# A change to a kernel

A Trainium2 kernel in raw Bass. Each change is traced through the code before it is run; then its result is given, and at the end why.

## The inputs

From the reference program:

~~~python
D_MODEL = 1024
BATCH = 1
SEQ = 256
DEPTH = 2
HEAD_DIM = 64
N_HEADS = D_MODEL // HEAD_DIM
SB_HEADS = N_HEADS // 4
DIL_HEADS = N_HEADS - SB_HEADS
DIL_PATTERNS = ((128, 1), (512, 4), (2048, 16))
DIL_GROUP_HEADS = DIL_HEADS // len(DIL_PATTERNS)
OUT_WIDTH = (SB_HEADS + DIL_GROUP_HEADS) * HEAD_DIM
BLOCK = 128
N_BUCKETS = 32
MAX_DISTANCE = 2048
D_FF = 2816
RWKV_HEAD = 64
RWKV_HEADS = D_MODEL // RWKV_HEAD
D_DECAY_LORA = 64
D_AAA_LORA = 64
D_GATE_LORA = 160
NORM_EPS = 1e-6
GN_EPS = 64e-5
NEG_INF = -1e30
N_EVEN = (DEPTH + 1) // 2
N_ODD = DEPTH // 2
D_PLE = 256
D_POOL = 512
D_CONV = D_MODEL - D_POOL
POOL_WINDOWS = (2, 4, 8, 16)
N_POOL_GROUPS = len(POOL_WINDOWS)
POOL_GROUP_DIM = D_POOL // N_POOL_GROUPS
CONV_WIDTH = 31
D_IN_PROJ = D_POOL + 2 * D_CONV
D_FF_DENSE = 2816
N_EXPERTS = 8
TOP_K = 2
D_FF_EXPERT = 3584
N_DENSE = (DEPTH + 1) // 2
N_MOE = DEPTH // 2
DEEPNORM_ALPHA = (2.0 * DEPTH) ** 0.25
DEEPNORM_BETA = (8.0 * DEPTH) ** -0.25
def setup_inputs(seed=0):
    out = dict(first_inputs(seed))
    for name, value in second_inputs(seed + 1).items():
        if name != "x":
            out[name + "_2"] = value
    return out
def setup_inputs(seed=0):
    import zlib
    import numpy as np
    out = dict(_drawn_inputs(seed))
    spreads = {}
    factors = {'attn_q_norm': 7.901,
     'attn_k_norm': 7.716,
     'rw_w1': 8.0,
     'rw_w2': 8.0,
     'rw_a2': 2.903,
     'rw_kk': 80.579,
     'rw_lnx_b': 8.0,
     'pool_scale_2': 23.347,
     'conv_b_2': 6.582,
     'conv_ln_g_2': 27.573,
     'conv_ln_b_2': 29.994}
    for name, (base, spread) in spreads.items():
        noise = np.random.default_rng([zlib.crc32(name.encode()), seed]).standard_normal(out[name].shape)
        drawn = base * np.exp(spread * noise) if base else spread * noise
        out[name] = __import__('jax').numpy.asarray(drawn.astype(out[name].dtype))
    for name, factor in factors.items():
        out[name] = (out[name] * factor).astype(out[name].dtype)
    return out
~~~

## The kernel

This version passes the check below. Parts that the changes do not touch are left out, as marked.

~~~python
from contextlib import ExitStack
import numpy as np
import concourse.bass as bass
from concourse import mybir
F32 = mybir.dt.float32
F32R = mybir.dt.float32r
ALU = mybir.AluOpType
ACT = mybir.ActivationFunctionType
AX_X = mybir.AxisListType.X
P = 128
D = 1024
T = 256
KT = D // P
TT = T // P
# ... lines 15 to 19 left out
HEAD = 64
# ... lines 21 to 23 left out
N_GROUPS = len(DIL_PATTERNS)
# ... lines 25 to 29 left out
RW_CHUNK = 64
# ... lines 31 to 36 left out
ALPHA = 4.0 ** 0.25
ARENA = 23296
RAW_SLOTS = 3
MORE_SLOTS = 2
MORE_RAW_AT = 9 * KT * T
AFTER_MIXES = {("rw_wo", 3): ("rw_wv", 3, 4), ("ffn_w_gate", 33): ("rw_wk", 3, 7), ("ffn_w_up", 33): ("rw_wr", 3, 8)}
# ... lines 43 to 49 stand in the diff
    ("attn_q_norm", 1), ("attn_k_norm", 1), ("pool_scale_2", 8), ("conv_w_2", 2 * CONV_WIDTH * 4),
    ("conv_b_2", 8), ("conv_ln_g_2", 8), ("conv_ln_b_2", 8), ("ln1_g_2", 16), ("ln1_b_2", 16),
    ("ln2_g_2", 16), ("ln2_b_2", 16), ("router_w_2", KT * N_EXPERTS),
]
PARAM_AT = {}
N_PARAM = 0
# ... lines 56 to 67 left out
N_LOGIT = P + 2 * P
def constant_arrays():
    row, col = np.arange(P)[:, None], np.arange(P)[None, :]
    c = np.zeros((P, N_CONST), np.float32)
    def put(name, value):
        at = CONST_AT[name]
# ... lines 74 to 84 left out
    put("restart", (np.arange(T)[None, :] % RW_CHUNK) != 0)
    before = (row < col).astype(np.float32)
    stick = np.concatenate([before, np.ones((P, P), np.float32), before], axis=1)
    dil = []
    for tile in range(TT):
        keys = np.arange(P * (tile + 1))[None, :]
        dist = tile * P + row - keys
        for window, r in DIL_PATTERNS:
            ok = (dist >= 0) & (dist <= window) & (dist % r == 0)
# ... lines 94 to 104 stand in the diff
    pick = np.zeros((N_EXPERTS, N_EXPERTS, P), np.float32)
    pick[np.arange(N_EXPERTS), np.arange(N_EXPERTS), :] = 1.0
    return {"consts": c, "stick_mask": stick, "dilated_mask": dil, "rwkv_masks": rw,
            "moe_tables": np.concatenate([(row < col).astype(np.float32), np.broadcast_to(col, (P, P)).astype(np.float32)],
                                         axis=1),
            "inverse_count": np.ascontiguousarray(count), "expert_rows": pick.reshape(N_EXPERTS, -1)}
def bucket_of_distance():
    d = np.arange(T)
    large = 16 + (np.log(np.maximum(d, 1) / 16.0) / np.log(MAX_DISTANCE / 16.0) * 16).astype(np.int64)
# ... lines 114 to 116 left out
    def several(name, first, n, split=True):
# ... lines 118 to 159 left out
    def step(self, name):
        self.count += 1
        if self.counted:
            assert self.value[name] == self.count, (name, self.value[name], self.count)
        else:
            assert name not in self.value, name
            self.value[name] = self.count
        return self.semaphore, 1
    def at(self, name):
        return self.semaphore, self.value[name] if self.counted else 1
# ... lines 170 to 183 left out
class Kernel:
    def __init__(self, nc, ctx, dram, out):
# ... lines 186 to 191 left out
        def track(name):
            self.tracks.append(Track(sem(name)))
# ... lines 194 to 205 left out
        hidden_hi, self.hidden_scratch = sb_rounded("hidden_hi", 4 * T)
        self.hidden = hidden_hi, sb("hidden_lo", 4 * T, F32R)
        self.x = sb("x_T", KT * T)
        at = nc.sbuf_base
        self.xn = sb("normed_T", KT * T)
        other_hi = nc.alloc_sbuf_tensor_at("other_source_hi", [P, KT * T], F32R, offset=at)
        at = nc.sbuf_base
        self.sq = sb("squares", KT * T)
        self.other_source = other_hi, nc.alloc_sbuf_tensor_at("other_source_lo", [P, KT * T], F32R, offset=at)
        self.arena_at = nc.sbuf_base
        self.arena = sb("arena", ARENA)
# ... lines 217 to 223 left out
        self.bank = [ctx.enter_context(nc.psum_tensor(f"bank{i}", [P, 512], F32)) for i in range(8)]
# ... lines 225 to 244 left out
        self.pair_mm = [track(f"pair{i}_products_done") for i in range(PAIRS)]
        self.pair_act = [track(f"pair{i}_scalar_done") for i in range(PAIRS)]
        self.pair_dve = [track(f"pair{i}_vector_done") for i in range(PAIRS)]
        self.pair_pool = [track(f"pair{i}_gpsimd_done") for i in range(PAIRS)]
# ... lines 249 to 272 left out
        first = min(n for n, (name, _, _) in enumerate(self.stream) if name.startswith("exp_"))
        self.first_wide = first
        turn = [RAW_SLOTS + i for i in range(MORE_SLOTS)] + [(first - len(AFTER_MIXES) + i) % RAW_SLOTS for i in range(RAW_SLOTS)]
        self.slot, self.landing, self.before = [], [], []
# ... lines 277 to 297 left out
    def col(self, name, i=0):
        return self.param[:, PARAM_AT[name] + i:PARAM_AT[name] + i + 1]
    def con(self, name):
        at = CONST_AT[name]
# ... lines 302 to 307 left out
        at = slice((j % HALVES) * HALF, (j % HALVES + 1) * HALF)
        return self.w_hi[:, at], self.w_lo[:, at]
    def taken(self, name, i, part=1):
# ... lines 311 to 314 left out
    n, part = k.halves[j]
    return k.raw_slots[k.slot[n]][:, part * HALF:(part + 1) * HALF]
def ahead(k, name, i, part, done, most=HALVES):
    n = k.unit[name, i]
    if part is None:
        before = [j for j, (m, _) in enumerate(k.halves) if m < n]
# ... lines 321 to 326 left out
def split_hi(k, name, i, part=None, most=HALVES):
    for j in ahead(k, name, i, part, k.hi_done, most):
# ... lines 329 to 334 left out
        k.act.copy(k.weights(j)[0], raw_half(k, j)).then_inc(k.w_hi_ready, 1)
        k.hi_done = j + 1
def split_lo(k, name, i, part=None, most=HALVES):
# ... lines 338 to 345 left out
def mm(k, dst, lhsT, rhs, start, stop, shared=False):
    return k.pe.matmul(dst, lhsT, rhs, start=start, stop=stop, skip_group_check=shared)
def mm3(k, dst, w, at, src, src_at, start, stop, shared, moving_weights=False):
    for i, (a, b) in enumerate(((0, 0), (0, 1), (1, 0))):
        lhsT, rhs = (src[b][:, src_at], w[a][:, at]) if moving_weights else (w[a][:, at], src[b][:, src_at])
        ins = mm(k, dst, lhsT, rhs, start and i == 0, stop and i == 2, shared)
    return ins
def source_hi(k, fill, i, piece, width=T, src_hi=None):
    src_hi = src_hi or k.src_hi
    k.act.copy(blk(k.source[0], i, width), piece).then_inc(*src_hi.step((fill, i)))
def source_lo(k, fill, i, piece, width=T, src_hi=None, src=None):
# ... lines 357 to 362 left out
def squares_scalar(k, f, z, n_k, ready):
    for i in range(n_k):
        ready(i)
        k.act.activation(blk(k.sq, i), blk(z, i), ACT.Square).then_inc(*k.norm_roots.step((f, "square", i)))
# ... lines 367 to 369 left out
        ins = mm(k, k.bank[bank][:, 0:T], k.con("ones"), blk(k.sq, i), i == 0, i == n_k - 1)
# ... lines 371 to 387 left out
        ins = mm(k, k.bank[bank][:, 0:T], k.con("ones"), blk(z, i), i == 0, i == n_k - 1)
# ... lines 389 to 449 left out
def ffn_tensor(k, f, tr, names, first, n, late=False):
    gate_name, up_name, down_name = names
    for i in range(n):
        banks = unit_banks(k, i)
        for part, name in ((0, gate_name), (1, up_name)):
# ... lines 455 to 471 left out
        if late and i == 0:
            k.pe.wait_ge(k.consts_landed, 16)
            k.pe.wait_ge(*k.square_sum.at((f, 1)))
            mm(k, k.bank[7][:, 0:T], k.con("ones"), blk(k.sq, 0), True, True).then_inc(*k.norm_sums.step((f, "square")))
# ... lines 476 to 492 left out
def ffn_scalar(k, f, tr, names, first, n, late=False):
    gate_name, up_name, down_name = names
    def silus(i):
        for b in range(2):
            piece = blk(k.act_buf, 2 * (i % 2) + b)
            k.act.wait_ge(*tr.hidden.at((f, i, b, "gate" if late else "gate_sum")))
            k.act.activation(piece, piece, ACT.Silu).then_inc(*tr.gates.step((f, i, b, "silu")))
    def low(i, b, tile, part):
        bank = unit_banks(k, i)[b][part]
        k.act.copy(blk(tile, 2 * (i % 2) + b), bank[:, T:2 * T]).then_inc(*tr.gates.step((f, i, b, ("gate", "up")[part])))
# ... lines 503 to 527 left out
def ffn_vector(k, f, tr, names, first, n, late=False):
# ... lines 529 to 533 left out
    def total(i, b, tile, part, name):
        piece = blk(tile, 2 * (i % 2) + b)
# ... lines 536 to 538 left out
    for i in range(n):
# ... lines 540 to 556 left out
        for b in range(2):
            j = 2 * (i % 2) + b
            piece = blk(k.act_buf, j)
# ... lines 560 to 588 left out
EXPERT_UNITS = D_FF_EXPERT // CHUNK
# ... lines 590 to 633 left out
def project_tensor(k, name, i, bank, fill=None, tokens_first=False, between=None):
# ... lines 635 to 665 left out
        at = 3 * A
# ... lines 667 to 676 left out
        self.slot = [self.work[:, 8 * T + i * cols:8 * T + (i + 1) * cols] for i in range(4)]
# ... lines 678 to 736 left out
    for tt in range(TT):
# ... lines 738 to 747 left out
    at = slice((MERGED_AT + 2 * u + s) * T, (MERGED_AT + 2 * u + s + 1) * T)
    for c in blocks:
        ins = mm3(k, k.bank[OUT_BANKS[c // 2]][:, (c % 2) * T:(c % 2 + 1) * T], k.weights(j), slice(c * P, (c + 1) * P),
                  k.source, at, u == 0 and s == 0 and c % 2 == 0, u == 1 and s == 1, True)
# ... lines 752 to 756 left out
    bank = k.bank[SUMS_BANK]
    k.pe.wait_ge(*k.square_sum.at(("attn", 1)))
    mm(k, bank[:, 0:T], k.con("ones"), blk(k.sq, 0), True, True)
    for tt in range(TT):
        ins = mm(k, bank[:, T + tt:T + tt + 1], k.sq[:, tt * P:(tt + 1) * P], k.con("ones")[:, 0:1], True, True)
    ins.then_inc(*k.norm_sums.step(("attn", "square")))
def stick_scores_tensor(k, a, h):
    rows, block, bank = slice(HEAD * (h % 2), HEAD * (h % 2) + HEAD), h // 2, k.bank[h]
# ... lines 765 to 771 left out
    bank, plus, between = k.bank[h], a.slot[h][:, N_LOGIT:2 * N_LOGIT], a.slot[h][:, 2 * N_LOGIT:3 * N_LOGIT]
# ... lines 773 to 779 left out
    rows, bank, wt = slice(HEAD * (h % 2), HEAD * (h % 2) + HEAD), k.bank[h], a.slot[h][:, 3 * N_LOGIT:4 * N_LOGIT]
# ... lines 781 to 790 left out
    for tt in (1, 0):
# ... lines 792 to 802 left out
def dilated_turn_tensor(k, a, j):
    for tt in (1, 0):
        n, lw = N_GROUPS * (tt + 1), a.task(j, tt)[:, 0:N_GROUPS * T]
        k.pe.wait_ge(*k.at_dve.at(("share", j, tt)))
        for p in range(n):
            ins = k.pe.transpose(task_banks(k, j, tt)[p // 4][:, p % 4 * P:(p % 4 + 1) * P], lw[:, p * P:(p + 1) * P],
                                 k.con("ident"))
            if p in (3, n - 1):
                ins.then_inc(*k.at_mm.step(("turned", j, tt, p // 4)))
def dilated_values_tensor(k, a, j):
    rows = slice(HEAD * (j % 2), HEAD * (j % 2) + HEAD)
    for tt in (1, 0):
        n, pt = N_GROUPS * (tt + 1), a.task(j, tt)[:, N_GROUPS * T:2 * N_GROUPS * T]
        k.pe.wait_ge(*k.at_act.at(("turned", j, tt, (n - 1) // 4)))
# ... lines 817 to 848 left out
        bank = k.bank[unit_bank(i)]
# ... lines 850 to 898 left out
        for tt in (1, 0):
# ... lines 900 to 908 left out
def dilated_exp_scalar(k, a, j):
    for tt in (1, 0):
        width, w4 = N_GROUPS * P * (tt + 1), a.task(j, tt)
        small = w4[:, 2 * N_GROUPS * T:2 * N_GROUPS * T + 4]
        k.act.wait_ge(*k.at_dve.at(("least", j, tt)))
        k.act.activation(w4[:, 0:width], w4[:, 0:width], ACT.Exp, bias=small[:, 1:2], scale=1.0,
                         accum_out=small[:, 2:3]).then_inc(*k.at_act.step(("exp", j, tt)))
def dilated_turn_scalar(k, a, j):
    for tt in (1, 0):
        n, pt = N_GROUPS * (tt + 1), a.task(j, tt)[:, N_GROUPS * T:2 * N_GROUPS * T]
        for p0 in range(0, n, 4):
            m = min(4, n - p0)
            k.act.wait_ge(*k.at_mm.at(("turned", j, tt, p0 // 4)))
            k.act.copy(pt[:, p0 * P:(p0 + m) * P], task_banks(k, j, tt)[p0 // 4][:, 0:m * P])\
                .then_inc(*k.at_act.step(("turned", j, tt, p0 // 4)))
def attention_vector(k):
# ... lines 925 to 985 left out
    for c in range(KT):
# ... lines 987 to 991 left out
        k.dve.scalar_tensor_tensor(blk(k.x, c), k.bank[OUT_BANKS[c // 2]][:, (c % 2) * T:(c % 2 + 1) * T], 1.0, blk(k.x, c),
                                   ALU.mult, ALU.add).then_inc(*k.x_added.step(("attn", c)))
def dilated_logits_vector(k, a, j):
    for tt in (1, 0):
# ... lines 996 to 998 left out
        small = w4[:, 2 * N_GROUPS * T:2 * N_GROUPS * T + 4]
# ... lines 1000 to 1007 left out
        k.dve.tensor_reduce(small[:, 0:1], w4[:, 0:width], AX_X, ALU.max).then_inc(*k.at_dve.step(("most", j, tt)))
        k.dve.wait_ge(*k.at_dve.at(("most", j, tt)))
        k.dve.tensor_scalar(small[:, 1:2], small[:, 0:1], -1.0, None, ALU.mult).then_inc(*k.at_dve.step(("least", j, tt)))
def dilated_share_vector(k, a, j):
    for tt in (1, 0):
        width, w4 = N_GROUPS * P * (tt + 1), a.task(j, tt)
        small = w4[:, 2 * N_GROUPS * T:2 * N_GROUPS * T + 4]
        k.dve.wait_ge(*k.at_act.at(("exp", j, tt)))
        k.dve.reciprocal(small[:, 3:4], small[:, 2:3]).then_inc(*k.at_dve.step(("inverse", j, tt)))
# ... lines 1017 to 1019 left out
def attention_gpsimd(k):
# ... lines 1021 to 1025 left out
    for i in range(GROUP_HEADS * N_GROUPS):
        piece, masked = (blk(tile, n, N_LOGIT) for tile, n in ((a.bias, i), (a.dmask, i % N_GROUPS)))
        k.pool.wait_ge(k.w_read, 20 + 3 * i)
        ins = k.pool.tensor_tensor(piece, piece, masked, ALU.add)
# ... lines 1030 to 1032 left out
    for u in range(3, 9):
# ... lines 1034 to 1036 left out
        k.pool.tensor_tensor(square, square, least, ALU.add).then_inc(*k.at_pool.step(("squares", u)))
class RwkvTiles:
    def __init__(self, k):
        A = KT * T
        self.ld, self.r, self.kx, self.a = (k.arena[:, i * A:(i + 1) * A] for i in range(4))
        self.g = k.arena[:, 5 * A:6 * A]
        self.xx = self.bonus = k.arena[:, 6 * A:7 * A]
        self.VN = k.arena[:, 10 * A:11 * A]
        self.xm = {MIX_W: self.VN, MIX_A: self.g, MIX_K: k.arena[:, 7 * A:8 * A], MIX_G: self.VN,
                   MIX_R: k.arena[:, 8 * A:9 * A], MIX_V: k.arena[:, 4 * A:5 * A]}
        at = 9 * A
        self.lora = k.arena[:, at:at + 4 * T]
        at += 4 * T
        self.WC = k.arena[:, at:at + KT * T // RW_CHUNK]
        at += KT * T // RW_CHUNK
# ... lines 1052 to 1058 stand in the diff
        self.homes = [(w[:, 0:A], w[:, A:2 * A]) for w in (k.w_hi_scratch[:, :], k.w_lo_scratch[:, :])]
        self.ar = k.arena[:, 0:2 * A].rearrange("p (w x) -> p w x", w=2)
MIX_R, MIX_W, MIX_K, MIX_V, MIX_A, MIX_G = range(6)
PAIRS = 2
UNITS = KT // PAIRS
ROUNDS = 26
# ... lines 1065 to 1078 left out
        earlier = RW_USES[n - 4]
# ... lines 1080 to 1092 left out
def rwkv_project_tensor(k, t, use, name, u, which):
    w = k.raw_unit(name, u)
    k.pe.wait_ge(*k.landed(k.unit[name, u]))
    bank = claim_bank(k, (use, u))
    for j in range(2):
        for kt in range(KT):
# ... lines 1099 to 1107 left out
    bank = claim_bank(k, ("norm", u))
    for i in range(2 * TT):
        ins = mm(k, bank[:, 2 * i:2 * i + 2], t.kk2[:, i * P:(i + 1) * P], k.con("head_ones")[:, 0:P:HEAD], True, True)
# ... lines 1111 to 1113 left out
    bank = claim_bank(k, ("inv", u))
    for i in range(2 * TT):
        ins = mm(k, bank[:, i * P:(i + 1) * P], t.tmp[:, i * P:(i + 1) * P], k.con("ident"), True, True)
# ... lines 1117 to 1119 left out
    bank = claim_bank(k, ("bonus", u))
    for j in range(2):
        ins = mm(k, bank[:, j * T:(j + 1) * T], k.con("head_ones"), blk(t.tmp, j), True, True)
    ins.then_inc(*k.rw_mm.step(("bonus", u)))
def turn_values_tensor(k, t, u):
    bank = claim_bank(k, ("turn", u))
# ... lines 1126 to 1136 left out
        bank = claim_bank(k, ("gate", c // 2))
# ... lines 1138 to 1149 left out
    for kt in blocks:
# ... lines 1151 to 1157 left out
def dense_tensor(k, t, p):
    u = p + 1
    if u < UNITS:
        keys = rwkv_project_tensor(k, t, "K", "rw_wk", u, MIX_K)
# ... lines 1162 to 1181 left out
def rwkv_tensor(k):
# ... lines 1183 to 1188 left out
        for kt in range(KT):
# ... lines 1190 to 1216 left out
    for p in range(UNITS):
        pairs = [pair_tensor(k, t, PAIRS * p + i, i) for i in range(PAIRS)]
        dense = dense_tensor(k, t, p)
# ... lines 1220 to 1228 left out
def values_scalar(k, t, u):
# ... lines 1230 to 1232 left out
    k.act.copy(t.v[u % 2], use_bank(k, ("V", u))[:, :]).then_inc(*k.rw_act.step(("V", u)))
def turned_scalar(k, t, u):
    k.act.wait_ge(*k.rw_mm.at(("turn", u)))
    k.act.copy(unit_of(t.VN, u), use_bank(k, ("turn", u))[:, :]).then_inc(*k.rw_act.step(("turn", u)))
def keys_scalar(k, t, u):
    k.act.wait_ge(*k.raw_taken.at(("rw_wk", u)))
    k.act.copy(unit_of(t.kx, u), use_bank(k, ("K", u))[:, :]).then_inc(*k.rw_act.step(("K", u)))
# ... lines 1240 to 1245 left out
def rate_scalar(k, t, u):
    k.act.wait_ge(*k.raw_taken.at(("rw_wr", u)))
    k.act.copy(unit_of(t.r, u), use_bank(k, ("R", u))[:, :]).then_inc(*k.rw_act.step(("R", u)))
def gate_scalar(k, t, c):
    k.act.wait_ge(*(k.raw_taken.at(("gate_out", 0)) if c == 3 else k.rw_mm.at(("gate", c))))
    k.act.copy(unit_of(t.g, c), use_bank(k, ("gate", c))[:, :]).then_inc(*k.rw_act.step(("gate", c)))
def rwkv_scalar(k):
# ... lines 1253 to 1255 left out
    k.act.dma_start(t.masks, k.dram["rwkv_masks"]).then_inc(k.rw_masks_landed, 16)
# ... lines 1257 to 1309 left out
        ins = dve.tensor_scalar(blk(t.kk, j), blk(t.kx, 2 * u + j), k.col("rw_kk", 2 * u + j), None, ALU.mult)
    ins.then_inc(*ve.step(("kk", u)))
def key_rate_vector(k, t, u):
    dve, ve = k.dve, k.rw_pre_dve
    for j in range(2):
        ins = dve.tensor_scalar(blk(t.tmp, j), blk(t.a, 2 * u + j), -1.0, k.col("rw_ka", 2 * u + j), ALU.add, ALU.mult)
    ins.then_inc(*ve.step(("ka", u)))
    dve.wait_ge(*ve.at(("ka", u)))
    dve.scalar_tensor_tensor(unit_of(t.kx, u), t.tmp, 1.0, unit_of(t.kx, u), ALU.add, ALU.mult).then_inc(*ve.step(("k", u)))
# ... lines 1319 to 1348 left out
        ins = dve.scalar_tensor_tensor(blk(t.tmp, j), blk(t.r, c), k.col("rw_rk", c), blk(t.kx, c), ALU.mult, ALU.mult)
# ... lines 1350 to 1363 left out
def rwkv_vector(k):
# ... lines 1365 to 1373 left out
    def mixed(which):
        for kt in range(KT):
            dve.scalar_tensor_tensor(blk(t.xm[which], kt), blk(t.xx, kt), k.col("rw_mix", which * KT + kt),
                                     blk(k.xn, kt), ALU.mult, ALU.add).then_inc(*k.rw_dve.step((which, kt)))
# ... lines 1378 to 1396 left out
    for step in (key_inverse_vector, key_scaled_vector, decayed_vector, rate_key_vector, rate_grown_vector, key_shrunk_vector):
# ... lines 1398 to 1416 left out
def rwkv_gpsimd(k):
# ... lines 1418 to 1421 left out
    k.pool.memset(k.hidden_scratch[:, :], 0.0).then_inc(*k.rw_zeroed.step("zeros"))
    k.pool.wait_ge(k.rw_masks_landed, 16)
    for kt in range(0, KT, PAIRS):
# ... lines 1425 to 1429 left out
N_MAT = 2 * TT
C = RW_CHUNK
QUADRANTS = ((0, 0), (1, 1), (0, 1), (1, 0))
def half_columns(z, size, which):
    return z.rearrange("p (q w b) -> p q w b", w=2, b=size)[:, :, which, :]
def dense(z, size):
    return z.rearrange("p (q b) -> p q b", b=size)
def part(i):
    return slice(i * HEAD, (i + 1) * HEAD)
class PairTiles:
    def __init__(self, k, t, kt, slot):
        first, second = t.homes[slot]
        self.sc_cols = first[:, 0:4 * N_MAT * C]
        self.sc = self.sc_cols.rearrange("p (m i w t) -> p m i w t", i=2, m=N_MAT, w=2)
# ... lines 1444 to 1467 stand in the diff
    z = PairTiles(k, t, kt, slot)
    pe, p, a, d, g = k.pe, k.pair_mm[slot], k.pair_act[slot], k.pair_dve[slot], k.pair_pool[slot]
    b0, b1 = z.b
    head_ones, ident = k.con("head_ones"), k.con("ident")
    if kt >= PAIRS:
        pe.wait_ge(*a.at((kt - PAIRS, "std")))
    pe.wait_ge(*k.rw_pre_dve.at(("ops", kt // PAIRS)))
    for s in range(TT):
        for i, src in enumerate((z.bt, z.kt_)):
            for h, c in QUADRANTS:
                at = (2 * s + i) * P
                mm(k, z.b[h][part(c), at:at + P].rearrange("p (w t) -> p w t", w=2), src[part(h), chunk_columns(s, c)],
# ... lines 1480 to 1512 stand in the diff
            pe.wait_ge(*g.at((kt, dst)))
            for s in range(TT):
                ins = pe.transpose(b1[:, s * P:(s + 1) * P], src[:, s * P:(s + 1) * P], ident)
            ins.then_inc(*p.step((kt, dst)))
        yield
        pe.wait_ge(*a.at((kt, "X", li)))
        if li == 0:
            pe.wait_ge(*d.at((kt, "TiT")))
# ... lines 1521 to 1533 stand in the diff
        s, c = divmod(n, 2)
# ... lines 1535 to 1549 stand in the diff
            for i in range(4):
                for h in range(2):
                    ins = mm(k, b0[part(h), i * C:(i + 1) * C], z.S[i][part(h), :],
                             z.ar[part(h), 1, chunk_columns(i // 2, i % 2)], True, True)
            ins.then_inc(*p.step((kt, "y_states")))
        yield
        pe.wait_ge(*a.at((kt, "U", n)))
        if n < 3:
            for h in range(2):
                m = 2 * s + h
                mm(k, b0[part(h), 0:HEAD], mat(z.KH, c, m), mat(z.VN, c, m), True, False)
                ins = mm(k, b0[part(h), 0:HEAD], mat(z.BH, c, m), mat(z.U, c, m), False, True)
            ins.then_inc(*p.step((kt, "S", n + 1)))
            yield
    pe.wait_ge(*a.at((kt, "y")))
    for s in range(TT):
        for c, h in QUADRANTS:
            m = 2 * s + h
            mm(k, z.b[c][part(h), s * C:(s + 1) * C], mat(z.U, c, m), z.MrbT[part(c), 2 * h + s, :], True, False)
            ins = mm(k, z.b[c][part(h), s * C:(s + 1) * C], mat(z.VN, c, m), z.MrkT[part(c), 2 * h + s, :], False, True)
# ... lines 1570 to 1572 left out
    mm(k, b0[:, 0:T], head_ones, z.y, True, True).then_inc(*p.step((kt, "sum")))
    yield
    pe.wait_ge(*a.at((kt, "y2")))
    mm(k, b0[:, 0:T], head_ones, z.y2, True, True).then_inc(*p.step((kt, "sum2")))
    yield
def pair_scalar(k, t, kt, slot):
    z = PairTiles(k, t, kt, slot)
    act, p, a, d = k.act, k.pair_mm[slot], k.pair_act[slot], k.pair_dve[slot]
    b0, b1 = z.b
    yield
    yield
    if kt < PAIRS:
# ... lines 1585 to 1591 stand in the diff
            act.copy(dst, b1[:, 0:T]).then_inc(*a.step((kt, name)))
        yield
        yield
    for n in range(4):
        s, c = divmod(n, 2)
        if n > 0:
            yield
        act.wait_ge(*p.at((kt, "U", n)))
        act.copy(z.U[part(c), s * P:(s + 1) * P], b1[part(c), 0:P]).then_inc(*a.step((kt, "U", n)))
        yield
        if n == 0:
            act.wait_ge(*p.at((kt, "S", 1)))
            act.copy(z.S[1], b0[:, 0:HEAD]).then_inc(*a.step((kt, "S", 1)))
        if n == 3:
            act.wait_ge(*p.at((kt, "y_states")))
            act.copy(z.y, b0[:, 0:T]).then_inc(*a.step((kt, "y")))
# ... lines 1608 to 1613 left out
    act.activation(z.y2, b0[:, 0:T], ACT.Sqrt, bias=k.con("eps_gn"), scale=1.0 / HEAD).then_inc(*a.step((kt, "std")))
    yield
def pair_vector(k, t, kt, slot):
    z = PairTiles(k, t, kt, slot)
    dve, p, a, d, g = k.dve, k.pair_mm[slot], k.pair_act[slot], k.pair_dve[slot], k.pair_pool[slot]
    b0, b1 = z.b
    def chained(ins, name):
        ins.then_inc(*d.step((kt, name)))
        dve.wait_ge(*d.at((kt, name)))
    for h in range(2):
# ... lines 1624 to 1640 stand in the diff
        last = li == len(LEVELS) - 1
        if earlier is not None:
            next(earlier, None)
        yield
        dve.wait_ge(*p.at((kt, "t", li)))
# ... lines 1646 to 1656 stand in the diff
        s, c = divmod(n, 2)
        if n > 0:
            if n == 1:
# ... lines 1660 to 1667 stand in the diff
        if n in (1, 2):
            dve.wait_ge(*p.at((kt, "S", n + 1)))
            dve.wait_ge(*(a.at((kt, "S", 1)) if n == 1 else d.at((kt, "S", n))))
            dve.scalar_tensor_tensor(z.S[n + 1], z.S[n], z.WC[:, n:n + 1], b0[:, 0:HEAD], ALU.mult, ALU.add)\
                .then_inc(*d.step((kt, "S", n + 1)))
# ... lines 1673 to 1675 left out
    for c in range(2):
        piece = z.y.rearrange("p (s c t) -> p s c t", s=TT, c=2)[:, :, c, :]
        ins = dve.tensor_tensor(piece, z.b[c][:, 0:P].rearrange("p (s t) -> p s t", s=TT), piece, ALU.add)
# ... lines 1679 to 1685 left out
def finish_vector(k, t, kt, slot):
# ... lines 1687 to 1692 left out
    dve.scalar_tensor_tensor(z.y, z.y, k.col("rw_lnx_g", kt), z.y2, ALU.mult, ALU.mult).then_inc(*d.step((kt, "y_scaled")))
# ... lines 1694 to 1696 left out
    dve.scalar_tensor_tensor(z.y, z.y, k.col("rw_lnx_b", kt), blk(t.bonus, kt), ALU.add, ALU.add)\
        .then_inc(*d.step((kt, "y_bonus")))
    yield
    dve.wait_ge(*d.at((kt, "y_bonus")))
    dve.wait_ge(*k.rw_act.at(("gate", 3)))
    dve.tensor_tensor(blk(t.r, kt), z.y, blk(t.g, kt), ALU.mult).then_inc(*d.step((kt, "out")))
def pair_gpsimd(k, t, kt, slot):
# ... lines 1704 to 1726 stand in the diff
    at = ARENA - 4 * TE_TAPS * P
    return k.arena[:, at + i * P:at + (i + 1) * P]
def taps_gpsimd(k, layer):
    for i in range(4 * TE_TAPS):
        g, j = i // TE_TAPS, i % TE_TAPS
        ins = k.pool.tensor_scalar(tap_matrix(k, i), k.con("ident"), k.col("conv_w_2", (layer * CONV_WIDTH + j) * 4 + g),
# ... lines 1733 to 1736 left out
        at = 0
# ... lines 1738 to 1777 left out
        ins = mm(k, k.bank[g][:, 0:T], w[:, g * P:(g + 1) * P], t.dd[:, g, :], True, True)
# ... lines 1779 to 1809 left out
    j, kt = k.half["w_out_2", 4 * layer + v, s], 2 * v + s
# ... lines 1811 to 1813 left out
        ins = mm3(k, k.bank[c // 2][:, (c % 2) * T:(c % 2 + 1) * T], k.weights(j), slice(c * P, (c + 1) * P),
                  k.source, slice(kt * T, (kt + 1) * T), kt == 0 and c % 2 == 0, kt == KT - 1, True)
# ... lines 1816 to 1818 left out
def mixer_scalar(k, layer):
# ... lines 1820 to 1826 left out
        bank, two = k.bank[4 + q % 4], slice(2 * (u % 2) * T, 2 * (u % 2) * T + 2 * T)
# ... lines 1828 to 1848 left out
    for g in range(4):
# ... lines 1850 to 1853 left out
        k.act.copy(blk(k.source[0], 4 + g), blk(t.y, g)).then_inc(*k.src_hi.step((f, g)))
# ... lines 1855 to 1857 left out
    for u in range(2):
        k.act.copy(blk(k.source[0], 2 + u, 2 * T), k.bank[6 + u][:, :]).then_inc(*k.src_hi.step((("point", layer), u)))
# ... lines 1860 to 1883 left out
def mixer_vector(k, layer):
# ... lines 1885 to 1931 left out
    for c in range(KT):
        if c % 2 == 0:
            k.dve.wait_ge(*(k.mix_mm.at((layer, "out", c // 2)) if c < KT - 2 else k.taken("w_out_2", 4 * layer + 3)))
        k.dve.scalar_tensor_tensor(blk(t.z, c), blk(k.x, c), ALPHA, k.bank[c // 2][:, (c % 2) * T:(c % 2 + 1) * T],
                                   ALU.mult, ALU.add).then_inc(*k.mix_dve.step((layer, "z", c)))
# ... lines 1937 to 1968 left out
        ins = k.pool.tensor_tensor(t.dd[:, i, :], t.sums[i][:, i, PAD_POOL:UP], t.inv[:, i, :], ALU.mult)
# ... lines 1970 to 1987 left out
def per_layer_scalar(k, layer, ready):
# ... lines 1989 to 1992 left out
    for i in range(2):
        k.act.copy(blk(k.hidden[0], i), blk(pT, i)).then_inc(*k.src_hi.step((("p", layer), i)))
# ... lines 1995 to 2024 left out
E = N_EXPERTS
class MoeTiles:
    def __init__(self, k):
        A = KT * T
        small = k.arena[:, 4096:4096 + 2 * 64]
        self.logits, self.order, self.first, self.second = (small[:, i * TT * E:(i + 1) * TT * E] for i in range(4))
# ... lines 2031 to 2034 left out
        self.earlier, self.ramp = k.arena[:, 6 * A:6 * A + P], k.arena[:, 6 * A + P:6 * A + 2 * P]
        self.rows = k.arena[0:E, 0:E * P]
        self.gT, self.wide = k.arena[0:E, 1024:1024 + T], k.arena[:, 1280:1280 + E * T]
# ... lines 2038 to 2048 left out
def route_tensor(k):
    t = MoeTiles(k)
    at = PARAM_AT["router_w_2"]
    for kt in range(KT):
        k.pe.wait_ge(*k.x_normed.at((("ln1", 1), kt)))
        ins = mm(k, k.bank[4][0:E, 0:T], k.param[:, at + kt * E:at + (kt + 1) * E], blk(k.x, kt), kt == 0, kt == KT - 1)
# ... lines 2055 to 2057 left out
    for tt in range(TT):
        ins = mm(k, k.bank[5][:, tt * E:(tt + 1) * E], t.gT[:, tt * P:(tt + 1) * P], k.con("ident")[0:E, 0:E], True, True)
    ins.then_inc(*k.route_mm.step("turned"))
    own_x_tensor(k, 1)
    own_x_tensor(k, 2)
    first, second = t.chosen[:, 0:E], t.chosen[:, E:2 * E]
# ... lines 2064 to 2070 left out
    mm(k, bank[:, 2 * E:3 * E], ones, second, False, True).then_inc(*k.route_mm.step("places"))
    own_x_tensor(k, 3)
def route_scalar(k):
# ... lines 2074 to 2076 left out
    k.act.dma_start(k.arena[:, 6 * A:6 * A + 2 * P], k.dram["moe_tables"]).then_inc(k.moe_landed, 16)
# ... lines 2078 to 2084 left out
def route_vector(k, tile_limit):
# ... lines 2086 to 2094 left out
    k.dve.wait_ge(*k.route_mm.at("turned"))
# ... lines 2096 to 2104 left out
    k.dve.tensor_tensor(t.chosen, t.first, t.second, ALU.add).then_inc(*k.route_dve.step("chosen"))
# ... lines 2106 to 2192 left out
def all_scalar(k):
# ... lines 2194 to 2203 left out
    for i in range(n):
        for u in (2 * i, 2 * i + 1):
            split_both(split_hi, k, EXPERT_IN, u)
        for b in range(2):
            j = 2 * (i % 2) + b
            piece = blk(k.act_buf, j)
# ... lines 2210 to 2220 left out
def all_vector(k):
# ... lines 2222 to 2227 left out
    for i in range(n):
        for u in (2 * i, 2 * i + 1):
            split_both(split_lo, k, EXPERT_IN, u)
        for b in range(2):
            j = 2 * (i % 2) + b
            piece, bank = blk(k.act_buf, j), k.bank[4 + j]
# ... lines 2234 to 2277 left out
def own_gather_tensor(k, t, p, banks):
    mt, sc, ve = k.own_mm, k.own_act, k.own_dve
# ... lines 2280 to 2310 left out
def own_gather_scalar(k, t, p, spare):
    mt, sc = k.own_mm, k.own_act
# ... lines 2313 to 2344 left out
def own_tensor(k):
    t = MoeTiles(k)
    mt, sc, ve = k.own_mm, k.own_act, k.own_dve
# ... lines 2348 to 2397 left out
    last = E * EXPERT_UNITS - 1
# ... lines 2399 to 2415 left out
def own_scalar(k):
    t = MoeTiles(k)
    mt, sc, ve = k.own_mm, k.own_act, k.own_dve
# ... lines 2419 to 2437 left out
    last = E * EXPERT_UNITS - 1
# ... lines 2439 to 2456 left out
def own_vector(k):
    t = MoeTiles(k)
    mt, sc, ve = k.own_mm, k.own_act, k.own_dve
# ... lines 2460 to 2474 left out
    def scatter(e, spare):
        for u in range(4):
            spare += 1
            piece = t.z[:, 2 * u * T:(2 * u + 2) * T]
# ... lines 2479 to 2483 left out
    last = E * EXPERT_UNITS - 1
    for n in range(last + 1):
# ... lines 2486 to 2492 left out
        piece = blk(k.act_buf, n % 2)
# ... lines 2494 to 2693 left out
~~~

## The check

Each version is built for the chip and then run in the instruction-level simulator with its race detector on. The run must end, and the outputs must be finite and agree with the reference within bounds. A version can fail by a data race, a semaphore race, a deadlock, NaN or inf, wrong values, a read of memory that it has not written, or a refusal by the build. The simulator fills memory that was never written with NaN and refuses most reads of bytes that still belong to an earlier tile. The race detector takes semaphore waits and drains, with what follows from them, as order. Queue order serves between TensorE's matmuls and transposes, except in the row-tile case below; on another engine it does not order a compute instruction's write after an earlier compute instruction's read, whatever the distance. It also counts as data races, when nothing orders them, two engines on one PSUM bank and 32-partition quadrant, reads included; two matmuls from different row tiles of one tiling mode into one bank and quadrant; and two Pool instructions in which different Q7 cores both read or both write the same 16 partitions, the cores being counted from each operand's start partition. A wait on an engine's compute instruction covers its earlier compute instructions. Most reads of SBUF or PSUM bytes last written under another tensor's name are refused, padding included.

## Change 1, to the kernel above

~~~diff
--- before.py
+++ after.py
@@ -43,7 +43,9 @@
 HALVES = 4
 HALF = UNIT // 2
 LEVELS = (2, 4, 8, 16, 32)
-N_RW_MASK = 10
+BLOCK = 32
+N_SMALL_MASK = 7
+RW_MASKS = 2 * RW_CHUNK + N_SMALL_MASK * BLOCK
 PARAMS = [
     ("ffn_norm", 4 * KT), ("mix_norm", 2 * KT), ("rw_mix", 6 * KT), ("rw_w0", KT), ("rw_a0", KT),
     ("rw_kk", KT), ("rw_ka", KT), ("rw_rk", KT), ("rw_lnx_g", KT), ("rw_lnx_b", KT),
@@ -94,11 +96,13 @@
             dil.append(np.where(ok, 0.0, NEG_INF).astype(np.float32))
     dil = np.concatenate(dil, axis=1)
     row6, col6 = row[0:RW_CHUNK], col[:, 0:RW_CHUNK]
-    rw = [row6 < col6, row6 <= col6]
-    for b in (1,) + LEVELS:
-        rw.append((row6 // (2 * b) == col6 // (2 * b)) & (row6 % (2 * b) < b) & (col6 % (2 * b) >= b))
-    rw += [rw[2].T, row6 == col6]
-    rw = np.tile(np.concatenate(rw, axis=1).astype(np.float32), (2, 1))
+    wide = np.tile(np.concatenate([row6 < col6, row6 <= col6], axis=1).astype(np.float32), (P // RW_CHUNK, 1))
+    row3, col3 = row[0:BLOCK], col[:, 0:BLOCK]
+    small = []
+    for b in (1,) + LEVELS[:-1]:
+        small.append((row3 // (2 * b) == col3 // (2 * b)) & (row3 % (2 * b) < b) & (col3 % (2 * b) >= b))
+    small += [small[0].T, row3 == col3]
+    rw = np.concatenate([wide, np.tile(np.concatenate(small, axis=1).astype(np.float32), (P // BLOCK, 1))], axis=1)
     t = np.arange(T)
     count = np.stack([1.0 / np.minimum(t + 1.0, w) for w in POOL_WINDOWS]).astype(np.float32)
     count = np.broadcast_to(count.reshape(1, -1), (P, 4 * T))
@@ -1052,7 +1056,7 @@
         self.states = k.arena[:, at:at + PAIRS * 4 * HEAD]
         at += PAIRS * 4 * HEAD
         self.root, self.inverse = k.arena[:, at:at + 8], k.arena[:, at + 8:at + 16]
-        self.masks = k.arena[:, ARENA - N_RW_MASK * RW_CHUNK:ARENA]
+        self.masks = k.arena[:, ARENA - RW_MASKS:ARENA]
         self.tmp, self.kk, self.kk2 = (k.xn[:, 2 * i * T:2 * (i + 1) * T] for i in range(3))
         self.grow, self.cum = k.source_scratch[0][:, :], k.source_scratch[1][:, :]
         self.v = [k.act_buf[:, 2 * i * T:2 * (i + 1) * T] for i in range(2)]
@@ -1444,24 +1448,37 @@
         self.MabT, self.MrbT = self.sc[:, :, 0, 0, :], self.sc[:, :, 0, 1, :]
         self.MakT, self.MrkT = self.sc[:, :, 1, 0, :], self.sc[:, :, 1, 1, :]
         at = 4 * N_MAT * C
-        self.Ti, self.TiT, self.U = (first[:, at + i * N_MAT * C:at + (i + 1) * N_MAT * C] for i in range(3))
-        self.lev = [second[:, i * N_MAT * C:(i + 1) * N_MAT * C] for i in range(2)]
+        self.Ti, self.TiT, self.M, self.X32 = (first[:, at + i * N_MAT * BLOCK:at + (i + 1) * N_MAT * BLOCK] for i in range(4))
+        at += 4 * N_MAT * BLOCK
+        self.U = first[:, at:at + N_MAT * C]
+        self.lev = [second[:, i * N_MAT * BLOCK:(i + 1) * N_MAT * BLOCK] for i in range(2)]
         self.KH, self.BH, self.Xs, self.y, self.y2 = (second[:, (2 + i) * T:(3 + i) * T] for i in range(5))
         self.VN = blk(t.VN, kt)
-        self.X = [k.sq[:, (slot * 4 + i) * N_MAT * C:(slot * 4 + i + 1) * N_MAT * C] for i in range(4)]
-        self.X.append(k.hidden_scratch[:, slot * N_MAT * C:(slot + 1) * N_MAT * C])
+        self.X = [k.sq[:, (slot * 4 + i) * N_MAT * BLOCK:(slot * 4 + i + 1) * N_MAT * BLOCK] for i in range(4)]
+        self.full = k.hidden_scratch[:, slot * N_MAT * C:(slot + 1) * N_MAT * C]
         self.S = [t.states[:, (slot * 4 + i) * HEAD:(slot * 4 + i + 1) * HEAD] for i in range(4)]
         self.b = k.bank[2 * slot], k.bank[2 * slot + 1]
         self.bt, self.kt_ = blk(t.a, kt), blk(t.kx, kt)
         self.WC = t.WC[:, kt * 4:(kt + 1) * 4]
         self.ar = t.ar[:, :, kt * T:(kt + 1) * T]
         self.masks, self.kt = t.masks, kt
-    def mask(self, i, n=1):
-        return self.masks[:, i * C:(i + n) * C].rearrange("p (o t) -> p o t", o=1).to_broadcast([P, N_MAT, n * C])
+    def wide_mask(self):
+        return self.masks[:, 0:2 * C].rearrange("p (o t) -> p o t", o=1).to_broadcast([P, N_MAT, 2 * C])
+    def mask(self, i, n=N_MAT):
+        at = 2 * C + i * BLOCK
+        return self.masks[:, at:at + BLOCK].rearrange("p (o t) -> p o t", o=1).to_broadcast([P, n, BLOCK])
 def chunk_columns(s, c):
     return slice(s * P + c * C, s * P + (c + 1) * C)
 def mat(z, c, m):
     return z[part(c), m * C:(m + 1) * C]
+def rows32(c, b):
+    return slice((2 * c + b) * BLOCK, (2 * c + b + 1) * BLOCK)
+def tile32(z, c, b, m):
+    return z[rows32(c, b), m * BLOCK:(m + 1) * BLOCK]
+def half_tile(bank, c, b, m, size):
+    return dense(bank[rows32(c, b), m * BLOCK // 2:(m + 1) * BLOCK // 2], size)
+def block_columns(s, c, b):
+    return slice(s * P + c * C + b * BLOCK, s * P + c * C + (b + 1) * BLOCK)
 def mats(z):
     return z.rearrange("p (m t) -> p m t", m=N_MAT)
 def pair_tensor(k, t, kt, slot):
@@ -1480,33 +1497,38 @@
                    z.ar[part(h), :, chunk_columns(s, c)], True, True)\
                     .then_inc(*p.step((kt, "sc", s, i, h, c)))
     yield
-    for s in range(TT):
-        for h, c in QUADRANTS:
-            if s == 0 and c == h:
-                pe.wait_ge(*d.at((kt, "sc", h)))
-            mm(k, mat(z.b[h], c, s), z.ar[part(h), 0, chunk_columns(s, c)], z.bt[part(h), chunk_columns(s, c)],
-               True, True)
-    for s in range(TT):
-        for h, c in QUADRANTS:
-            ins = mm(k, mat(z.b[h], 1 - c, 2 + s), z.bt[part(h), chunk_columns(s, c)],
-                     z.ar[part(h), 0, chunk_columns(s, c)], True, True)
+    for turned in range(2):
+        for s in range(TT):
+            for b in range(2):
+                for h, c in QUADRANTS:
+                    if turned == 0 and s == 0 and b == 0 and c == h:
+                        pe.wait_ge(*d.at((kt, "sc", h)))
+                    keys, rates = z.bt[part(h), block_columns(s, c, b)], z.ar[part(h), 0, block_columns(s, c, b)]
+                    lhsT, rhs = (keys, rates) if turned else (rates, keys)
+                    ins = mm(k, tile32(z.b[h], c, b, 2 * turned + s), lhsT, rhs, True, True)
     ins.then_inc(*p.step((kt, "ab")))
     yield
     for li, size in enumerate(LEVELS):
         last = li == len(LEVELS) - 1
         pe.wait_ge(*d.at((kt, "t", li - 1)))
-        pe.wait_ge(*g.at((kt, "level", li)))
-        lev, X = z.lev[li % 2], z.X[li]
-        for m in range(N_MAT):
-            for c in range(2):
-                ins = mm(k, dense(b0[part(1 - c), m * C // 2:(m + 1) * C // 2], size), mat(lev, c, m),
-                         half_columns(mat(z.Ti, c, m), size, 0), True, True)
+        if last:
+            for m in range(N_MAT):
+                for c in range(2):
+                    ins = mm(k, tile32(b0, c, 1, m), z.MabT[rows32(c, 0), m, BLOCK:C], tile32(z.Ti, c, 0, m), True, True)
+        else:
+            pe.wait_ge(*g.at((kt, "level", li)))
+            lev, X = z.lev[li % 2], z.X[li]
+            for m in range(N_MAT):
+                for c in range(2):
+                    for b in range(2):
+                        ins = mm(k, half_tile(b0, c, b, m, size), tile32(lev, c, b, m),
+                                 half_columns(tile32(z.Ti, c, b, m), size, 0), True, True)
         ins.then_inc(*p.step((kt, "x", li)))
         if li == 1:
             pe.wait_ge(*k.rw_act.at(("turn", kt // PAIRS)))
             for m in range(N_MAT):
                 for c in range(2):
-                    ins = mm(k, mat(b1, 1 - c, m), z.MakT[part(c), m // 2 + m % 2 * 2, :], mat(z.VN, c, m), True, True)
+                    ins = mm(k, mat(b1, c, m), z.MakT[part(c), m // 2 + m % 2 * 2, :], mat(z.VN, c, m), True, True)
             ins.then_inc(*p.step((kt, "Xs")))
         elif 1 < li < 4:
             dst, src = (("BH", z.bt), ("KH", z.kt_))[li - 2]
@@ -1521,13 +1543,18 @@
         elif li < 4:
             pe.wait_ge(*a.at((kt, ("Xs", "BH", "KH")[li - 1])))
         for m in range(N_MAT):
+            if last:
+                for c in range(2):
+                    ins = mm(k, tile32(b1, c, 0, m), tile32(z.X32, c, 1, m), tile32(z.TiT, c, 1, m), True, True)
+                continue
             for c in range(2):
-                ins = mm(k, dense(b1[part(c), m * C // 2:(m + 1) * C // 2], size), mat(X, c, m),
-                         half_columns(mat(z.TiT, c, m), size, 1), True, True)
-            if not last:
-                for c in range(2):
-                    ins = mm(k, dense(b0[part(1 - c), m * C // 2:(m + 1) * C // 2], size), mat(z.TiT, c, m),
-                             half_columns(mat(X, c, m), size, 0), True, True)
+                for b in range(2):
+                    ins = mm(k, half_tile(b1, c, b, m, size), tile32(X, c, b, m),
+                             half_columns(tile32(z.TiT, c, b, m), size, 1), True, True)
+            for c in range(2):
+                for b in range(2):
+                    ins = mm(k, half_tile(b0, c, b, m, size), tile32(z.TiT, c, b, m),
+                             half_columns(tile32(X, c, b, m), size, 0), True, True)
         ins.then_inc(*p.step((kt, "t", li)))
         yield
     for n in range(4):
@@ -1535,15 +1562,16 @@
         if n > 0:
             pe.wait_ge(*(a.at((kt, "S", 1)) if n == 1 else d.at((kt, "S", n))))
             for h in range(2):
-                ins = mm(k, z.b[h][part(1 - c), P:P + HEAD], z.ar[part(h), 0, chunk_columns(s, c)], z.S[n][part(h), :],
+                ins = mm(k, z.b[h][part(c), P:P + HEAD], z.ar[part(h), 0, chunk_columns(s, c)], z.S[n][part(h), :],
                          True, True)
             ins.then_inc(*p.step((kt, "keys", n)))
             yield
             pe.wait_ge(*d.at((kt, "Xs", n)))
         else:
             pe.wait_ge(*d.at((kt, "tt", len(LEVELS) - 1)))
+            pe.wait_ge(*g.at((kt, "full")))
         for h in range(2):
-            ins = mm(k, b1[part(c), h * HEAD:(h + 1) * HEAD], mat(z.TiT, 1 - c, 2 * h + s), mat(z.Xs, 1 - c, 2 * s + h),
+            ins = mm(k, b1[part(c), h * HEAD:(h + 1) * HEAD], mat(z.full, c, 2 * h + s), mat(z.Xs, c, 2 * s + h),
                      True, True)
         ins.then_inc(*p.step((kt, "U", n)))
         if n == 3:
@@ -1585,7 +1613,11 @@
         act.wait_ge(*k.rw_zeroed.at("zeros"))
     for li, size in enumerate(LEVELS):
         act.wait_ge(*p.at((kt, "x", li)))
-        act.copy(half_columns(z.X[li], size, 0), dense(b0[:, 0:N_MAT * C // 2], size)).then_inc(*a.step((kt, "X", li)))
+        if li == len(LEVELS) - 1:
+            ins = act.copy(z.X32, b0[:, 0:N_MAT * BLOCK])
+        else:
+            ins = act.copy(half_columns(z.X[li], size, 0), dense(b0[:, 0:N_MAT * BLOCK // 2], size))
+        ins.then_inc(*a.step((kt, "X", li)))
         if 0 < li < 4:
             name, dst = (("Xs", z.Xs), ("BH", z.BH), ("KH", z.KH))[li - 1]
             act.wait_ge(*p.at((kt, name)))
@@ -1624,17 +1656,22 @@
         half = 2 * N_MAT * C
         dve.wait_ge(*p.at((kt, "sc", 1, 1, h, 1 - h)))
         dve.tensor_tensor(z.sc_cols[:, h * half:(h + 1) * half].rearrange("p (m x) -> p m x", m=N_MAT),
-                          z.b[h][:, :].rearrange("p (m x) -> p m x", m=N_MAT), z.mask(0, 2), ALU.mult)\
+                          z.b[h][:, :].rearrange("p (m x) -> p m x", m=N_MAT), z.wide_mask(), ALU.mult)\
             .then_inc(*d.step((kt, "sc", h)))
     yield
     dve.wait_ge(*p.at((kt, "ab")))
     for h in range(2):
-        for to, at, mask in ((z.Ti, 0, 8), (z.TiT, P, 2)):
-            dve.tensor_tensor(mats(to)[:, 2 * h:2 * h + 2, :], z.b[h][:, at:at + P].rearrange("p (m t) -> p m t", m=2),
-                              z.mask(mask)[:, 0:2, :], ALU.mult).then_inc(*d.step((kt, "T0", h, mask)))
-    dve.wait_ge(*d.at((kt, "T0", 1, 2)))
-    dve.tensor_tensor(mats(z.Ti), mats(z.Ti), z.mask(9), ALU.add).then_inc(*d.step((kt, "t", -1)))
-    dve.tensor_tensor(mats(z.TiT), mats(z.TiT), z.mask(9), ALU.add).then_inc(*d.step((kt, "TiT")))
+        ins = dve.tensor_copy(z.M[:, 2 * h * BLOCK:2 * (h + 1) * BLOCK], z.b[h][:, 2 * BLOCK:4 * BLOCK])
+    ins.then_inc(*d.step((kt, "M")))
+    for h in range(2):
+        dve.tensor_tensor(mats(z.Ti)[:, 2 * h:2 * h + 2, :],
+                          z.b[h][:, 0:2 * BLOCK].rearrange("p (m t) -> p m t", m=2),
+                          z.mask(5, 2), ALU.mult).then_inc(*d.step((kt, "T0", h)))
+    dve.wait_ge(*d.at((kt, "M")))
+    dve.tensor_tensor(mats(z.TiT), mats(z.M), z.mask(0), ALU.mult).then_inc(*d.step((kt, "TiT0")))
+    dve.wait_ge(*d.at((kt, "TiT0")))
+    dve.tensor_tensor(mats(z.Ti), mats(z.Ti), z.mask(6), ALU.add).then_inc(*d.step((kt, "t", -1)))
+    dve.tensor_tensor(mats(z.TiT), mats(z.TiT), z.mask(6), ALU.add).then_inc(*d.step((kt, "TiT")))
     yield
     earlier = finish_vector(k, t, kt - PAIRS, slot) if kt >= PAIRS else None
     for li, size in enumerate(LEVELS):
@@ -1646,11 +1683,17 @@
         dve.wait_ge(*(d.at((kt, "t", li - 1))))
         if li == 0:
             dve.wait_ge(*d.at((kt, "TiT")))
-        piece = half_columns(z.TiT, size, 1)
-        dve.tensor_tensor(piece, piece, dense(b1[:, 0:N_MAT * C // 2], size), ALU.add).then_inc(*d.step((kt, "tt", li)))
-        if not last:
+        if last:
+            for c in range(2):
+                ins = dve.tensor_copy(mats(z.full)[rows32(c, 0), :, BLOCK:C],
+                                      b1[rows32(c, 0), 0:N_MAT * BLOCK].rearrange("p (m t) -> p m t", m=N_MAT))
+            ins.then_inc(*d.step((kt, "tt", li)))
+        else:
+            piece = half_columns(z.TiT, size, 1)
+            dve.tensor_tensor(piece, piece, dense(b1[:, 0:N_MAT * BLOCK // 2], size), ALU.add)\
+                .then_inc(*d.step((kt, "tt", li)))
             piece = half_columns(z.Ti, size, 0)
-            dve.tensor_tensor(piece, piece, dense(b0[:, 0:N_MAT * C // 2], size), ALU.add)\
+            dve.tensor_tensor(piece, piece, dense(b0[:, 0:N_MAT * BLOCK // 2], size), ALU.add)\
                 .then_inc(*d.step((kt, "t", li)))
         yield
     for n in range(4):
@@ -1660,8 +1703,8 @@
                 dve.wait_ge(*a.at((kt, "Xs")))
             dve.wait_ge(*p.at((kt, "keys", n)))
             for h in range(2):
-                piece = mat(z.Xs, 1 - c, 2 * s + h)
-                ins = dve.tensor_tensor(piece, z.b[h][part(1 - c), P:P + HEAD], piece, ALU.add)
+                piece = mat(z.Xs, c, 2 * s + h)
+                ins = dve.tensor_tensor(piece, z.b[h][part(c), P:P + HEAD], piece, ALU.add)
             ins.then_inc(*d.step((kt, "Xs", n)))
             yield
         yield
@@ -1704,23 +1747,28 @@
     z = PairTiles(k, t, kt, slot)
     pool, p, d, g = k.pool, k.pair_mm[slot], k.pair_dve[slot], k.pair_pool[slot]
     def level(li):
-        pool.tensor_tensor(mats(z.lev[li % 2]), z.MabT, z.mask(3 + li), ALU.mult).then_inc(*g.step((kt, "level", li)))
+        pool.tensor_tensor(mats(z.lev[li % 2]), mats(z.M), z.mask(1 + li), ALU.mult).then_inc(*g.step((kt, "level", li)))
     def hat(src, name):
         src3 = src.rearrange("p (c t) -> p c t", t=C)
         wc = z.WC.rearrange("p (c o) -> p c o", o=1).to_broadcast([P, T // C, C])
         pool.tensor_tensor(src3, src3, wc, ALU.mult).then_inc(*g.step((kt, name)))
-    pool.wait_ge(*d.at((kt, "sc", 1)))
+    pool.wait_ge(*d.at((kt, "M")))
     level(0)
     yield
     level(1)
-    pool.wait_ge(*p.at((kt, "ab")))
     hat(z.bt, "BH")
     yield
     hat(z.kt_, "KH")
-    for li in range(len(LEVELS) - 2):
+    for li in range(len(LEVELS) - 3):
         pool.wait_ge(*p.at((kt, "x", li)))
         level(li + 2)
         yield
+    pool.wait_ge(*d.at((kt, "tt", len(LEVELS) - 2)))
+    for c in range(2):
+        for b in range(2):
+            ins = pool.tensor_copy(mats(z.full)[rows32(c, b), :, b * BLOCK:(b + 1) * BLOCK], mats(z.TiT)[rows32(c, b), :, :])
+    ins.then_inc(*g.step((kt, "full")))
+    yield
 TE_TAPS = 13
 VP, UP = T + PAD_CONV, T + PAD_POOL
 def tap_matrix(k, i):
~~~

### Trace

1. Hunks in order.
- Constants: `BLOCK = 32`, `RW_MASKS` = 2·64 + 7·32 = 352 columns (640 before).
- `constant_arrays`: a 128-column wide mask, then seven 32-column masks: b = 1, 2, 4, 8, 16 (indices 0 to 4), the transpose of index 0 (5), identity (6).
- `t.masks`: the last 352 columns of the arena.
- `PairTiles`: `Ti`, `TiT`, new `M`, `X32` at 128 columns each; `lev` and `X` shrink to 128; `full` takes 256 columns of `hidden_scratch`; helpers `rows32`, `tile32`, `half_tile`, `block_columns`.
- `pair_tensor` "ab": 32 matmuls into `z.b[h]` tiles of 32×32.
- Levels: 32×32 matmuls into `b0` and `b1`; the last level goes through `MabT`, `X32`; "Xs", "keys", "U" move from `1 - c` to `c`; new wait on `g` "full".
- `pair_scalar`: last level copies `b0` into `X32`.
- `pair_vector`: fills `M`, `Ti`, `TiT`; last level copies `b1` into `full`.
- `pair_gpsimd`: levels read `M`; the wait on "ab" goes; four copies into `full`.

2. Shapes and space. `first` is A = 2048 columns: scores 1024, four tiles 512, `U` 256, total 1792. The mask array is 128 + 224 = 352 columns, equal to `RW_MASKS`. `X` uses at most 8·128 columns of `sq`. Everything shrinks, so no space sum is needed. The Trainium skill page "TensorE: Matmul & The Clock Gate" states that the row tile follows the operands' start partition and the column tile the output's, at 0/32/64/96; `rows32` yields exactly those starts, and both operands of each new matmul start on one partition.

3. "ab" matmuls. Operands are `part(h)` (64 partitions from 0 or 64) by 32 columns; the output is `tile32(z.b[h], c, b, 2 * turned + s)`. For h = 0 every matmul uses rows 0 to 63 and bank `b0`; for h = 1 rows 64 to 127 and bank `b1`. Do two row tiles meet in a bank here? No: the bank is indexed by h, as the row tile is. The waits `d.at((kt, "sc", h))` fire at (h, c) = (0,0) and (1,1), the first two `QUADRANTS`, before the first write of each bank, which closes the write after VectorE's read.

4. Levels 0 to 3. Each "x" matmul reads `tile32(lev, c, b, m)` and `tile32(z.Ti, c, b, m)` at partition (2c+b)·32 and writes `half_tile(b0, c, b, m, size)` at the same partitions: (c,b) = (0,0) row 0 into quadrant 0, (0,1) row 32 into quadrant 1, (1,0) row 64 into quadrant 2, (1,1) row 96 into quadrant 3. The "t" matmuls into `b1` and `b0` follow the same diagonal. Each quadrant of each bank therefore sees one 32-row tile. The matmuls of step 3 are 64-row tiles, another tiling mode, and `pe.wait_ge(*d.at((kt, "t", li - 1)))` follows them through VectorE's wait on "ab".

5. Last level, li = 4, "x". `mm(k, tile32(b0, c, 1, m), z.MabT[rows32(c, 0), m, BLOCK:C], tile32(z.Ti, c, 0, m), ...)`: c = 0 is row 0 into quadrant 1 of `b0`, c = 1 row 64 into quadrant 3. At li = 3 quadrant 1 of `b0` was written from row 32 and quadrant 3 from row 96, in the same 32×32 mode. Is that pair ordered by a semaphore? TensorE waits on `d` ("t", 3), which VectorE steps after `dve.wait_ge(*p.at((kt, "t", li)))`, the increment on the last li = 3 matmul. Ordered, and that wait also covers VectorE's read of `b0`.

6. Last level, "t". `tile32(b1, c, 0, m)` from `tile32(z.X32, c, 1, m)`: row 32 into quadrant 0, row 96 into quadrant 2. The earlier writers from rows 0 and 64 are behind the same wait ("t", 3); VectorE's read of `b1` ("tt", 3) is stepped before ("t", 3) and is covered. `pe.wait_ge(*a.at((kt, "X", li)))` covers `X32`. `act.copy(z.X32, b0[:, 0:N_MAT * BLOCK])` reads all four quadrants; quadrants 0 and 2 hold finite leftovers of step 3 and level 3, all written, and TensorE reads only quadrants 1 and 3 of `X32`.

7. 64-row matmuls. "Xs": row `part(c)` into `b1` `part(c)`, so c = 0 and c = 1 take separate quadrant pairs. "keys": row h into bank h. "U": row `part(c)` into `b1[part(c)]`; `Xs` is now written, updated and read at `c` in all three places. "S" writes `b0[part(h)]` from row c; at n = 1 the "keys" write into `b0` (row 0, quadrants 2, 3) and the "S" write (row 64) are separated by the waits ("Xs", 1) and ("U", 1). Matrix index: `full` follows m = 2h+s as `M` and `Ti` do, and "U" reads `2 * h + s`. Consistent.

8. VectorE start. `M` is copied from columns 64 to 127 of each bank, with one step on the second copy; a wait on it covers the first. `dve.wait_ge(*d.at((kt, "M")))` precedes the read of `M`; the wait on "TiT0" covers both "T0" writes before the identity add. `M` and `X32` lie in `first`, under the name that held the old `TiT`, and are written whole before any read.

9. GpSimd waits. The removed wait on "ab" guarded `hat(z.bt, "BH")`, which overwrites `bt` that TensorE reads. `pool.wait_ge(*d.at((kt, "M")))` replaces it, since VectorE steps "M" after `dve.wait_ge(*p.at((kt, "ab")))`. Levels 2 and 3 wait on ("x", 0) and ("x", 1) before reusing `lev`. The yields: two, then two in the loop, then one, five as before. In the tensor, scalar and vector generators no yield is added or removed.

10. The four Pool copies into `full`. Input and output both start at `rows32(c, b)`: partitions 0, 32, 64, 96, 32 each. The check counts Q7 cores from each operand's start partition and refuses different cores both reading or both writing the same 16 partitions. The four copies touch disjoint partitions, so they do not meet each other. The neighbours do matter. `k.pool.memset(k.hidden_scratch[:, :], 0.0)` starts at partition 0, so partitions 32 to 47 fall to core 2. The copy (c,b) = (0,1) starts at 32, so the same partitions fall to core 0; both instructions write them, and the same bytes. Does a wait order them? ScalarE waits on `rw_zeroed` for kt < PAIRS before ("X", li); TensorE waits on ("X", 3) before ("t", 3); VectorE waits on that before ("tt", 3); Pool waits on ("tt", 3). The memset is ordered.

11. Other Pool neighbours. `level(3)` of the same slot is covered: ("tt", 3) follows ("x", 3), which waited on `g` ("level", 3). The other slot shares the Pool queue. Its copies use the same partition starts in the same order, so core k meets the same partitions: no mismatch. After the copies come `level(0)` and `hat` of kt+2, 128 partitions from 0. `pool.wait_ge(*d.at((kt, "M")))` for slot 0 follows `a` (kt−2, "std"), hence "U" and `g` "full" of slot 0. Does it cover slot 1's copies, stepped on `pair_pool[1]`? No printed line makes slot 0's tracks wait on slot 1's; an order could pass through TensorE's in-order waits, as it waits on slot 1's "full" many rounds before the next "sc" matmuls. That wait, on the issuing engine, precedes "ab" of kt+2, so the chain holds. Slot 1's `level(3)` against slot 0's copies is covered likewise only if TensorE's wait on it precedes slot 0's ("t", 3); a round-by-round interleave gives x(slot 0), x(slot 1), then t, but the interleaving lines are left out. The bytes are disjoint in any case.

12. `full` contents. Diagonal blocks come from Pool, the upper right block (rows `rows32(c, 0)`, columns 32 to 63) from VectorE, disjoint bytes; the lower left stays zero from the memset. The upper right block is (X32)ᵀ·TiT₁₁ with X32 = M₀₁ᵀ·Ti₀₀, giving TiT₀₀·M₀₁·TiT₁₁, the block inverse term. Rewrites at kt+2 follow the "U" reads through "std". TensorE waits on both "tt" 4 and "full".

13. Weighing. No fault follows from the printed lines. The riskiest new accesses are the off-diagonal 32×32 matmuls, closed by `pe.wait_ge(*d.at((kt, "t", li - 1)))`, and the Pool copies at starts 32, 64, 96, closed by `pool.wait_ge(*d.at((kt, "tt", len(LEVELS) - 2)))`. A residual Pool core conflict across slots is possible, not shown. The forecast is a pass.

Verdict before the run: it passes the check (chance of passing: 62 in 100).

### Result

The version passed the check. It also gave the right result on a Trainium2 chip.

## Why change 1 passed

A near version failed with a data race:

~~~text
PsumBankConflict: PSUM bank conflict (core 0): Activation READ(bank0) and the earlier DVE READ(bank0) both use PSUM bank 0, partitions 0-31, and nothing orders them: the earlier instruction is DVE instruction #863 and engine Activation is only synchronized with DVE instructions through #859.
Prior Instruction I-46673 : DVE TensorTensor out=[dt.float32@weights_hi_scratch_49_set+1152:[[4096, 128], [1, 64]]] in=[dt.float32@bank0_set+64:[[512, 128], [1, 64]], dt.float32@arena_set+23072:[[23296, 128], [0, 2], [1, 32]]] op=AluOpType.mult  update:S[pair0_vector_done]++1
[cut]
~~~

From that version to this one:

~~~diff
--- before.py
+++ after.py
@@ -1609,8 +1609,4 @@
     b0, b1 = z.b
     yield
-    act.wait_ge(*p.at((kt, "ab")))
-    for h in range(2):
-        ins = act.copy(z.M[:, 2 * h * BLOCK:2 * (h + 1) * BLOCK], z.b[h][:, 2 * BLOCK:4 * BLOCK])
-    ins.then_inc(*a.step((kt, "M")))
     yield
     if kt < PAIRS:
@@ -1666,9 +1662,13 @@
     dve.wait_ge(*p.at((kt, "ab")))
     for h in range(2):
-        for to, at, mask in ((z.Ti, 0, 5), (z.TiT, 2 * BLOCK, 0)):
-            dve.tensor_tensor(mats(to)[:, 2 * h:2 * h + 2, :],
-                              z.b[h][:, at:at + 2 * BLOCK].rearrange("p (m t) -> p m t", m=2),
-                              z.mask(mask, 2), ALU.mult).then_inc(*d.step((kt, "T0", h, mask)))
-    dve.wait_ge(*d.at((kt, "T0", 1, 0)))
+        ins = dve.tensor_copy(z.M[:, 2 * h * BLOCK:2 * (h + 1) * BLOCK], z.b[h][:, 2 * BLOCK:4 * BLOCK])
+    ins.then_inc(*d.step((kt, "M")))
+    for h in range(2):
+        dve.tensor_tensor(mats(z.Ti)[:, 2 * h:2 * h + 2, :],
+                          z.b[h][:, 0:2 * BLOCK].rearrange("p (m t) -> p m t", m=2),
+                          z.mask(5, 2), ALU.mult).then_inc(*d.step((kt, "T0", h)))
+    dve.wait_ge(*d.at((kt, "M")))
+    dve.tensor_tensor(mats(z.TiT), mats(z.M), z.mask(0), ALU.mult).then_inc(*d.step((kt, "TiT0")))
+    dve.wait_ge(*d.at((kt, "TiT0")))
     dve.tensor_tensor(mats(z.Ti), mats(z.Ti), z.mask(6), ALU.add).then_inc(*d.step((kt, "t", -1)))
     dve.tensor_tensor(mats(z.TiT), mats(z.TiT), z.mask(6), ALU.add).then_inc(*d.step((kt, "TiT")))
@@ -1746,5 +1746,5 @@
 def pair_gpsimd(k, t, kt, slot):
     z = PairTiles(k, t, kt, slot)
-    pool, p, a, d, g = k.pool, k.pair_mm[slot], k.pair_act[slot], k.pair_dve[slot], k.pair_pool[slot]
+    pool, p, d, g = k.pool, k.pair_mm[slot], k.pair_dve[slot], k.pair_pool[slot]
     def level(li):
         pool.tensor_tensor(mats(z.lev[li % 2]), mats(z.M), z.mask(1 + li), ALU.mult).then_inc(*g.step((kt, "level", li)))
@@ -1753,5 +1753,5 @@
         wc = z.WC.rearrange("p (c o) -> p c o", o=1).to_broadcast([P, T // C, C])
         pool.tensor_tensor(src3, src3, wc, ALU.mult).then_inc(*g.step((kt, name)))
-    pool.wait_ge(*a.at((kt, "M")))
+    pool.wait_ge(*d.at((kt, "M")))
     level(0)
     yield
~~~

The tightest place is the evacuation of `b0` and `b1` after "ab", which feeds `M`, `Ti` and `TiT`. The rule is on the Trainium skill page "PSUM — Partial Sum Buffer": two engines on one bank and 32-partition quadrant collide, reads against reads included. The message applies the same rule.

The near version filled `M` with `act.copy(z.M[...], z.b[h][:, 2 * BLOCK:4 * BLOCK])`, while VectorE read the same banks. Each side waited only on `p.at((kt, "ab"))`. The message's I-46673 reads `bank0_set+64` with mask `arena_set+23072`, which is 23296 − 352 + 128, or `z.mask(0)`. It writes offset 1152, which is 1024 + 128, or `TiT`. That is the `TiT` multiply for h = 0. The Activation instruction is not named; it is likely that copy of `M`.

The passing version leaves these reads on one engine. `dve.tensor_copy` fills `M`, and `TiT` is built from `M` in SBUF after `dve.wait_ge(*d.at((kt, "M")))`. ScalarE next reads `b0` after ("x", 0). TensorE steps that behind `pe.wait_ge(*d.at((kt, "t", li - 1)))`, and ("t", -1) follows all four VectorE bank reads. `pool.wait_ge(*d.at((kt, "M")))` follows the new writer and still keeps `hat(z.bt, "BH")` behind "ab". The near version was not shown run on a chip.

The trace in hindsight. One phrase is false: step 2 says that everything shrinks, but `first` held 1024 + 3·256 = 1792 columns before and holds 1792 now, and `full` takes the 256 columns that the fifth `X` had; everything still fits. Steps 4 to 6, 9 and 10 closed real risks with the right waits and carried the forecast. The place where the near version broke was passed over: step 8 recorded VectorE's copy into `M` but never asked which engines read `b0` and `b1` after "ab". Step 4 quoted the wait on ("t", li − 1) only for TensorE's writes, not for ScalarE's later read. Step 13 therefore ranked other accesses as riskiest. Step 11 rested on the left-out interleaving lines and guessed their order. The pass shows that the detector found no Pool core conflict across slots."}

To carry over. When a change adds a reader of a PSUM bank that another engine also evacuates, list every engine touching that bank and quadrant between two TensorE writes. A shared wait on the producing matmul does not order two readers against each other.
